# A change to a kernel

A Trainium2 kernel in Tile. Each change is traced through the code before it is run; then its result is given, and at the end why.

## The inputs

From the reference program:

~~~python
D_MODEL = 1024
BATCH = 1
SEQ = 256
DEPTH = 2
HEAD_DIM = 64
N_RWKV_HEADS = 8
D_RWKV = N_RWKV_HEADS * HEAD_DIM
N_DIFF_HEADS = 4
D_DIFF = N_DIFF_HEADS * 2 * HEAD_DIM
DECAY_LORA = 64
AAA_LORA = 64
GATE_LORA = 128
RWKV_COLS = 3 * D_RWKV + DECAY_LORA + AAA_LORA + GATE_LORA
AB_COLS = RWKV_COLS + 3 * D_DIFF
RWKV_GN_EPS = 64e-5
ROPE_THETA = 500000.0
ROPE_DIM = HEAD_DIM // 4
Q_BLOCK = 128
CHUNK = 128
GMLP_GROUPS = 8
D_GMLP = D_MODEL
D_FF = 2816
CONV_W = 3
N_AB = (DEPTH + 1) // 2
N_C = DEPTH // 2
DEEPNORM_ALPHA = (2 * DEPTH) ** 0.25
DEEPNORM_BETA = (8 * DEPTH) ** -0.25
GRID_W = 64
CTX_LEN = 256
EPS = 1e-6
NEG_BIG = -1e30
LB_FLOOR = 1e-30
N_BRANCH = 3
BRANCH_WIDTH = D_MODEL // 2
FOURIER_GROUPS = 4
FOURIER_WIDTH = BRANCH_WIDTH
FOURIER_GROUP_DIM = FOURIER_WIDTH // FOURIER_GROUPS
ATTN_HEADS = BRANCH_WIDTH // HEAD_DIM
ATTN_KV_HEADS = ATTN_HEADS // 4
ATTN_WIDTH = ATTN_HEADS * HEAD_DIM
KV_WIDTH = ATTN_KV_HEADS * HEAD_DIM
WINDOW = 128
BLOCK = 128
def setup_inputs(seed=0):
    out = dict(first_inputs(seed))
    for name, value in second_inputs(seed + 1).items():
        if name != "x":
            out[name + "_2"] = value
    return out
def setup_inputs(seed=0):
    import zlib
    import numpy as np
    out = dict(_drawn_inputs(seed))
    spreads = {}
    factors = {'ab_w2': 8.0,
     'ab_k_k': 8.0,
     'ab_k_a': 7.64,
     'ab_lnx_g': 7.168,
     'ab_lnx_b': 8.0,
     'ab_lam_q1': 4.671,
     'ab_lam_k1': 7.075,
     'ab_lam_q2': 4.602,
     'ab_lam_k2': 6.369,
     'ab_subln_g': 5.317,
     'c_b_in': 8.0,
     'c_ln_g': 6.485,
     'c_ln_b': 8.0,
     'c_b_s': 4.903,
     'ln1_b': 3.574,
     'ffn_conv_b': 8.0,
     'ln2_b': 3.637,
     'ctx_2': 3.973,
     'norm1_g_2': 8.0,
     'norm2_g_2': 4.62,
     'q_norm_g_2': 8.0,
     'k_norm_g_2': 8.0,
     'attn_sink_2': 8.0,
     'hgrn_lb_logits_2': 8.0,
     'hgrn_norm_g_2': 8.0}
    for name, (base, spread) in spreads.items():
        noise = np.random.default_rng([zlib.crc32(name.encode()), seed]).standard_normal(out[name].shape)
        drawn = base * np.exp(spread * noise) if base else spread * noise
        out[name] = __import__('jax').numpy.asarray(drawn.astype(out[name].dtype))
    for name, factor in factors.items():
        out[name] = (out[name] * factor).astype(out[name].dtype)
    return out
~~~

## The kernel

This version passes the check below. Parts that the changes do not touch are left out, as marked.

~~~python
import math
from contextlib import ExitStack
import numpy as np
import concourse.bass as bass
import concourse.tile as tile
from concourse import mybir
F32 = mybir.dt.float32
F32R = mybir.dt.float32r
U8 = mybir.dt.uint8
AF = mybir.ActivationFunctionType
ALU = mybir.AluOpType
AX = mybir.AxisListType
# ... lines 13 to 15 left out
KC = D // 128
# ... lines 17 to 44 left out
    at, o = {}, 0
    for n, c in rows:
        at[n] = (o, c)
        o += c
    return at, o
ROW_AT, NROWS = _offs(ROWS)
# ... lines 51 to 69 left out
def _consts():
# ... lines 71 to 86 left out
    same = (s // 64) == (t // 64)
    strict = (same & (s < t)).astype(f)
    incl = (same & (s <= t)).astype(f)
    cst["wmask"] = np.concatenate([strict, incl, strict, incl], 1)
    lv = [((s // (2 * b) == t // (2 * b)) & (s // b % 2 == 0) & (t // b % 2 == 1)).astype(f)
          for b in (1, 2, 4, 8, 16, 32)]
    cst["wlev"] = np.concatenate([m[:, :64] + m[:, 64:] for m in lv], 1)
    cst["ident2"] = np.concatenate([np.eye(64, dtype=f)] * 2, 0)
# ... lines 95 to 104 left out
    ar = ((tok // 64).astype(f)[:, None] * inv2).astype(f)
    ac = ((tok % 64).astype(f)[:, None] * inv2).astype(f)
    c2 = np.concatenate([np.cos(ar), np.cos(ar), np.cos(ac), np.cos(ac)], 1)
    s2 = np.concatenate([-np.sin(ar), np.sin(ar), -np.sin(ac), np.sin(ac)], 1)
# ... lines 109 to 120 left out
def _pack(i):
# ... lines 122 to 133 left out
    o["w_ab_out"] = _pack_c(i["ab_w_out"][0])
# ... lines 135 to 194 left out
class Kern:
    def __init__(self, tc, A, out, es, upto=None, dbg=None):
        self.tc, self.nc, self.A, self.out, self.es = tc, tc.nc, A, out, es
# ... lines 198 to 201 left out
        mk = lambda n, b, **k: es.enter_context(tc.tile_pool(name=n, bufs=b, **k))
        self.cp = mk("const", 1)
# ... lines 204 to 219 left out
    def ts(self, out, a, s1, s2=None, op0=ALU.mult, op1=ALU.add, eng=None):
        if s2 is None:
# ... lines 222 to 237 left out
        return self.pF.tile([128, 512], F32, name="sf")
# ... lines 239 to 264 left out
    def consts(self):
        nc, A, cp = self.nc, self.A, self.cp
        dq = nc.gpsimd
        def ld(name, src, shape, dt=F32, q=None):
            t = cp.tile(shape, dt, name=name)
# ... lines 270 to 276 left out
        self.mhalf = cp.tile([128, 1], F32, name="mhalf")
        self.pool.memset(self.mhalf, -0.5)
        self.ones = cp.tile([128, 128], F32, name="ones")
# ... lines 280 to 282 left out
        raw = self.wr.tile([128, 1024], F32, name="wraw")
        self.nc.sync.dma_start(raw[:, :n], ap)
        hi = (pool or self.wh).tile([128, 1024], F32R, name="whi")
# ... lines 286 to 291 left out
    def w_stat(self, out, hi, lo, xh, xl, nk, start=True, stop=True, k0=0):
# ... lines 293 to 298 left out
    def w_stat_steps(self, out, hi, lo, xh, xl, nk):
        for k in range(0, nk, 2):
            self.w_stat(out, hi[:, k * 128:], lo[:, k * 128:], xh, xl, 2, k == 0, k == nk - 2, k)
            yield
    def w_stat_k(self, items, xh, xl, nk=KC):
# ... lines 304 to 310 left out
    def w_mov(self, outs, hi, lo, xh, xl, nk, ncol, toks, first, last, k0=0):
# ... lines 312 to 325 left out
    def wide_gemm(self, w, cb, xh, xl):
        banks = [self.pmm(), self.pmm()]
        for kk in range(4):
            hi, lo = self.wload(w[cb * 4 + kk])
            for t in range(2):
                self.w_wide(banks[t], hi, lo, xh, xl, 2 * kk, t, kk == 0, kk == 3)
        return banks
    def nat_gemm(self, w, cb, xh, xl, toks, nh=2):
        banks = [self.pmm() for _ in range(len(toks) // 2)]
        outs = [banks[i // 2][:, (i % 2) * 256:(i % 2) * 256 + 256] for i in range(len(toks))]
        for h in range(nh):
            hi, lo = self.wload(w[cb * nh + h])
            self.w_mov(outs, hi, lo, xh, xl, 4, 256, toks, h == 0, h == nh - 1, k0=4 * h)
        return [b.rearrange("p (t c) -> p t c", t=2) for b in banks]
    def first_block(self):
        tc, nc, A = self.tc, self.nc, self.A
        with ExitStack() as es:
            mk = lambda n, b: es.enter_context(tc.tile_pool(name=n, bufs=b))
            self.fx = mk("fx", 1)
            fz = mk("fz", 1)
            self.lp = fz
            z = fz.tile([128, 2 * D], F32, name="z")
            xh = self.fx.tile([128, KC, S], F32R, name="xh")
            xl = self.fx.tile([128, KC, S], F32R, name="xl")
            with tc.tile_pool(name="xt", bufs=1) as xp:
                xraw = xp.tile([128, KC * S], F32, name="xraw")
                head = []
                for i in range(4):
                    if i % 2 == 0:
                        head.append(self.wload(A["w_rwkv"][12 + i // 2]))
                    c = slice(i * 512, i * 512 + 512)
                    nc.sync.dma_start(xraw[:, c], A["xT"][:, c])
                    self.split(xh.rearrange("p k t -> p (k t)")[:, c],
# ... lines 359 to 371 stand in the diff
            with tc.tile_pool(name="gy", bufs=1) as yp:
                yh, yl = self.gmlp(yp, xh, xl)
                rows = self.norm_rows(2)
                self.nat_out(A["w_c_out"], yh, yl, z, 0)
            xh, xl = self.layer_norm(z, "ln1", 1, rows)
            self.conv_ffn(1, xh, xl, z, self.second_setup)
            with self.norm_pool() as ap:
                self.layer_norm(z, "ln2", 1, None, ap)
                self.norm_half(ap, 0, 1, 0)
    def norm_rows(self, i):
        rows = self.lr.tile([128, 2, D], F32, name="lrow")
# ... lines 383 to 389 stand in the diff
                kk = 2 * early + i
# ... lines 391 to 396 stand in the diff
            for cb in range(2):
                for kk, (hi, lo) in zip(kks, tiles[cb]):
                    self.w_wide(banks[cb][t], hi, lo, yh, yl, 2 * kk, t, False, kk == kks[1])
                self.z_add(z, cb, t, banks[cb][t], ALPHA)
    def z_add(self, z, cb, t, ps, scale):
        zs = z[:, t * D + cb * 512:t * D + cb * 512 + 512]
        self.stt(zs, zs, scale, ps, ALU.mult, ALU.add)
    def layer_norm(self, z, nm, l, rows, final=None):
        lp = self.lp
        zv = z.rearrange("p (t g c) -> p t g c", t=2, g=2)
        if final:
            self.ss_new()
            banks = [self.pss(), self.pss(), self.psf(), self.pst()]
        else:
            banks = [self.pst(), self.pst(), self.pss(), self.pss()]
        for t in range(2):
            st = lp.tile([128, 2, 6], F32, name=f"st{t}")
            mv = lp.tile([128, 2], F32, name=f"mv{t}")
            rs = lp.tile([128, 1], F32, name=f"rs{t}")
            for g in range(2):
                self.dve.bn_stats(st[:, g], zv[:, t, g])
            self.dve.bn_aggr(mv, st)
            self.ts(rs, mv[:, 1:2], 1e-5, op0=ALU.add)
            self.rsqrt(rs, rs, 0.0)
            for h in range(2):
                v = z[:, t * D + h * 512:t * D + h * 512 + 512]
                self.ts(v, v, mv[:, 0:1], rs, ALU.subtract, ALU.mult)
                for k in range(4 * h, 4 * h + 4):
                    o = k % 2 * 256 + t * 128
                    self.tr(banks[k // 2][:, o:o + 128], z[:, t * D + k * 128:t * D + k * 128 + 128])
        if not final:
            xh = self.fx.tile([128, KC, S], F32R, name="xh")
            xl = self.fx.tile([128, KC, S], F32R, name="xl")
        for k in range(KC):
# ... lines 431 to 436 left out
            xf = lp.tile([128, S], F32, name="xf", bufs=3)
# ... lines 438 to 454 left out
    def conv_ffn(self, l, xh, xl, z, hook):
        A = self.A
        with ExitStack() as es:
            mk = lambda n, b: es.enter_context(self.tc.tile_pool(name=n, bufs=b))
            hp, gp = mk("ffh", 2), mk("ffg", 2)
            for c0, n in FF_GROUPS:
                hh = hp.tile([128, 8, S], F32R, name="hh")
                hl = hp.tile([128, 8, S], F32R, name="hl")
                for cp in range(n // 2):
                    banks = [self.pmm(), self.pmm()]
                    todo = [(v, j) for v in range(2) for j in range(2)]
                    load = lambda v, j, **k: self.wload(A[f"w_up{l}"][2 * (c0 + 2 * cp + j) + v], **k)
                    out = lambda v, j: banks[v][:, j * 256:(j + 1) * 256]
                    if c0 == 0 and cp == 0:
                        head, todo = todo[:3], todo[3:]
                        head = [(out(v, j), *load(v, j, pool=None if v else self.hw), j == 0) for v, j in head]
                        self.fill(3)
                        self.w_stat_k(head, xh, xl)
# ... lines 473 to 478 left out
                    for j in range(2):
                        c = c0 + 2 * cp + j
# ... lines 481 to 489 left out
                    sl = slice(2 * cp, 2 * cp + 2)
                    self.split(hh[:, sl], hl[:, sl], th)
                    if cp:
                        self.do_later(2)
                    if l == 0 and c0 == 8:
                        self.fill(1)
# ... lines 496 to 511 left out
    def gmlp(self, yp, xh, xl):
        A, nc = self.A, self.nc
        with ExitStack() as es:
            mk = lambda n, b: es.enter_context(self.tc.tile_pool(name=n, bufs=b))
# ... lines 516 to 528 left out
            head = [(half(banks[k // 2], k), *self.wload(A["w_c_u"][k], pool=self.hw if k < 2 else None), k % 2 == 0)
                    for k in range(3)]
            self.fill(2)
            self.w_stat_k(head, xh, xl)
# ... lines 533 to 556 left out
                self.ts(v[:, t], v[:, t], mv[:, t, 0:1], rs[:, t:t + 1], ALU.subtract, ALU.mult)
            yh = yp.tile([128, KC, S], F32R, name="yh")
            yl = yp.tile([128, KC, S], F32R, name="yl")
            def mix(kp):
                ps = self.pst()
                m = tp.tile([128, 2, 2, 128], F32, name="m")
                for j in range(2):
                    g = 2 * kp + j
                    for t in range(2):
                        self.mm(ps[:, j * 256 + t * 128:j * 256 + t * 128 + 128], v[:, t, g * 128:(g + 1) * 128], wst[:, g])
                    self.stt(m[:, j], ps[:, j * 256:j * 256 + 256].rearrange("p (t c) -> p t c", t=2),
                             self.col("c_ln_g", g), bs[:, g].unsqueeze(1).to_broadcast([128, 2, 128]), ALU.mult, ALU.add)
                sl = slice(2 * kp, 2 * kp + 2)
                mf = m.rearrange("p j t c -> p j (t c)")
                self.mul(mf, mf, uT[:, sl])
                self.split(yh[:, sl], yl[:, sl], mf)
            for k in range(3, KC):
                if k % 2 == 0 or k == 3:
                    ps = self.pmm()
                self.w_stat(half(ps, k), *self.wload(A["w_c_u"][k]), xh, xl, KC)
                gelu_u(ps, k)
                if k == 3:
                    self.do_later(4)
                if k >= 4:
                    mix(k - 4)
        return yh, yl
    def shift_mix(self, pool, bank, chunks, tag):
        n = len(chunks)
        pr = pool.tile([128, 2, S + 1], F32, name="pr")
        self.pool.memset(pr[:, :, 0:1], 0.0)
        self.act.copy(pr[:, :n, 1:], bank.rearrange("p (j t) -> p j t", j=2)[:, :n])
        d = pool.tile([128, 2, S], F32, name="d")
        self.sub(d[:, :n], pr[:, :n, 0:S], pr[:, :n, 1:])
        xs = pool.tile([128, 2, S], F32, name=tag)
# ... lines 591 to 597 stand in the diff
            wk = mk("wk", 1)
            rows = wk.tile([128, NROWS], F32, name="rows")
            row = lambda n: rows[:, ROW_AT[n][0]:ROW_AT[n][0] + ROW_AT[n][1]]
            wmask = wk.tile([128, 512], F32, name="wmask")
            wlev = wk.tile([128, 6, 64], F32, name="wlev")
            ident2 = wk.tile([128, 64], F32, name="ident2")
            rope = wk.tile([128, 2, 2, 8], F32, name="rope")
            reset = wk.tile([128, S], F32, name="reset")
            self.pool.memset(reset, 1.0)
            self.pool.memset(reset.rearrange("p (c t) -> p c t", t=64)[:, :, 0:1], 0.0)
            hc = wk.tile([128, 4, 4], F32, name="hc")
            self.ts(hc[:, 0], self.col("w0", 0, 4), 0.5)
            self.ts(hc[:, 1], self.col("a0", 0, 4), 0.5)
            self.ts(hc[:, 2], self.col("k_a", 0, 4), 0.5)
            self.ts(hc[:, 3], self.col("k_a", 0, 4), -0.5, 1.0)
            ar = wk.tile([128, 4, 2, 256], F32, name="ar")
            bt = wk.tile([128, 4, S], F32, name="bt")
            kt = wk.tile([128, 4, S], F32, name="kt")
            vn = wk.tile([128, 2, 512], F32, name="vn")
            bn = wk.tile([128, 2, 512], F32, name="bn")
            kn = wk.tile([128, 2, 512], F32, name="kn")
            gn = wk.tile([128, 2, 512], F32, name="gn")
            pend = wk.tile([128, 4, 4], F32, name="pend")
            bon = wk.tile([128, 2, 8], F32, name="bon")
            wr = A["w_rwkv"]
            def proj(chunks, tiles=(None, None)):
                ps = self.pmm()
                for j, c in enumerate(chunks):
                    hi, lo = tiles[j] or self.wload(wr[c])
                    self.w_stat(ps[:, j * 256:(j + 1) * 256], hi, lo, xh, xl, KC)
                return ps
            df = mk("df", 1)
            qT = df.tile([128, 4, S], F32, name="qT")
            kT = df.tile([128, 4, S], F32, name="kT")
            vd = df.tile([128, 2, 512], F32, name="vd")
            with ExitStack() as es2:
# ... lines 634 to 640 left out
                xsl = self.shift_mix(p1, proj((12, 13), head), (12, 13), "xsl")
# ... lines 642 to 645 left out
                for t in range(2):
                    ps = self.pst()
                    self.mm(ps, lt[:, 1, t * 128:(t + 1) * 128], wg2)
                    self.act.copy(gn[:, t], ps)
                for j in range(4):
# ... lines 651 to 668 left out
                    self.pool.tensor_copy(pend[:, j], P[:, :, 64])
# ... lines 670 to 688 left out
                    av = ar[:, j].rearrange("p t (s c i) -> p t s c i", s=2, c=2)
# ... lines 690 to 694 left out
                    self.stt(bt[:, j], a, -1.0, Pi, ALU.mult, ALU.mult)
# ... lines 696 to 698 left out
                    self.mul(kt[:, j], k2, Pi)
# ... lines 700 to 704 left out
                    self.dve.tensor_copy(bon[:, :, 2 * j:2 * j + 2],
                                         ps[:, 0:4].rearrange("p (t e) -> p t e", t=2))
                    ps = self.pss()
                    for i, src in enumerate((bt, kt)):
                        for t in range(2):
                            self.tr(ps[:, i * 256 + t * 128:i * 256 + t * 128 + 128],
                                    src[:, j, t * 128:(t + 1) * 128])
                    pv = ps.rearrange("p (i t d) -> p i t d", i=2, t=2)
                    self.act.copy(bn[:, :, js], pv[:, 0])
                    self.act.copy(kn[:, :, js], pv[:, 1])
                    if j == 0:
                        nc.sync.dma_start(rope, A["k_rope1"].rearrange("p (s t d) -> p s t d", s=2, t=2))
                    next(dp, None)
                nc.sync.dma_start(wmask, A["k_wmask"])
                nc.sync.dma_start(wlev, A["k_wlev"].rearrange("p (l t) -> p l t", l=6))
                nc.sync.dma_start(ident2, A["k_ident2"])
                nc.sync.dma_start(rows, A["rows"].partition_broadcast(128))
                self.ts(row("lnx_g"), row("lnx_g"), 8.0)
                for j in range(0, 4, 2):
                    vs = self.shift_mix(pp, proj((8 + j, 9 + j)), (8 + j, 9 + j), "kr")
                    ps = self.pss()
                    for i in range(2):
                        for t in range(2):
                            self.tr(ps[:, i * 256 + t * 128:i * 256 + t * 128 + 128],
                                    vs[:, i, t * 128:(t + 1) * 128])
                    pv = ps.rearrange("p (i t d) -> p t i d", i=2, t=2)
                    self.act.copy(vn[:, :, j * 128:j * 128 + 256].rearrange("p t (i d) -> p t i d", i=2), pv)
                for _ in dp:
                    pass
            self.dump("ar", ar)
            self.dump("bt", bt)
            self.dump("kt", kt)
            self.yh = self.fx.tile([128, KC, S], F32R, name="xh")
# ... lines 738 to 747 stand in the diff
        tp = inv.enter_context(self.tc.tile_pool(name="wt", bufs=2))
        ap_ = inv.enter_context(self.tc.tile_pool(name="wa", bufs=1))
        Ms = [[], []]
        Q = [[None, None], [None, None]]
        A0, Ts = ([[None, None], [None, None]] for _ in range(2))
        groups = [(t, g) for t in range(2) for g in range(2)]
        es_ = (slice(0, 64), slice(64, 128))
        bc = lambda ap: ap.unsqueeze(1).to_broadcast([128, 4, 64])
        v4 = lambda ps: ps[:, 0:256].rearrange("p (a b) -> p a b", a=4)
        def each(f):
            calls = [lambda i=i, e=e: f(i, e) for i in range(4) for e in es_]
            self.run_after(calls[0](), calls[1:])
        turn = 0
        for t, g in groups:
            m0 = ap_.tile([128, 4, 64], F32, name=f"m0{t}{g}")
            for jj, j in enumerate((2 * g, 2 * g + 1)):
                banks = [self.pmm(), self.pmm()] if turn % 2 else [self.pss(), self.pss()]
                turn += 1
                tk = slice(t * 128, t * 128 + 128)
                halves = list(zip(banks, es_))[::-1]
                self.mm_run([(ps[:, i * 256:i * 256 + 256], w[e, j, tk], ar[e, j, t], {})
                             for i, w in ((1, kt), (0, bt)) for ps, e in halves])
                for i, ps in enumerate(banks):
                    for e in es_:
                        self.act.copy(m0[e, 2 * jj + i], ps[e, e])
                    m = mp.tile([128, 3, 128], F32, name="M")
                    self.mul(m.rearrange("p a b -> p (a b)"), ps[:, 128:512], wmask[:, 128:512])
                    Ms[t].append(m)
            q = qp.tile([128, 4, 64], F32, name=f"Q{t}{g}")
            self.mul(q, m0, bc(wlev[:, 0]), self.pool)
            self.add(q, q, bc(ident2), self.pool)
            Q[t][g], A0[t][g] = q, m0
        for t, g in groups:
# ... lines 781 to 785 left out
        for lev in range(1, 6):
            for t, g in groups:
                q, T = Q[t][g], Ts[t][g]
                N = tp.tile([128, 4, 64], F32, name="N", bufs=3)
                self.mul(N, A0[t][g], bc(wlev[:, lev]), self.pool)
                pz = v4(self.pss())
                each(lambda i, e: self.mm(pz[e, i], N[e, i], T[e, i]))
                Z = tp.tile([128, 4, 64], F32, name="Z", bufs=3)
# ... lines 794 to 801 left out
                if g:
                    self.fill(1)
                    next(side, None)
        inv.close()
        cp = mk("wc", 2)
# ... lines 807 to 809 left out
        for t in range(2):
            ps = self.pst()
            for h in range(8):
                self.mm(ps[:, hv(h)], Ms[t][h][:, 1], vn[:, t, hv(h)])
            X0 = cp.tile([128, 512], F32, name="X0")
            self.act.copy(X0, ps)
            X0s.append(X0)
            Us.append(cp.tile([128, 512], F32, name="U"))
        states = []
        def step(t, c):
            st_prev = states[-1] if states else None
            X0, U, Qs = X0s[t], Us[t], Q[t]
            r = slice(64 * c, 64 * c + 64)
            if st_prev is not None:
                pe2 = [self.pst(), self.pst()]
                for h in range(8):
                    j, e = je(h)
                    self.mm(pe2[h % 2][r, j * 64:(j + 1) * 64], ar[e, j, t, 64 * c:64 * c + 64], st_prev[e, j])
                xv = X0[r].rearrange("p (j e v) -> p j e v", e=2, v=64)
                for e in range(2):
                    self.add(xv[:, :, e], xv[:, :, e], pe2[e][r, 0:256].rearrange("p (j v) -> p j v", j=4))
            ps = self.pst()
            for h in range(8):
                self.mm(ps[r, hv(h)], Qs[h // 4][r, h % 4], X0[r, hv(h)])
            self.act.copy(U[r], ps[r])
            if t == 1 and c == 1:
                return
            ps = self.pst()
            for i, (w, x) in enumerate(((kn[r, t], vn[r, t]), (bn[r, t], U[r]))):
                for h in range(8):
                    j, e = je(h)
                    self.mm(ps[e, j * 64:(j + 1) * 64], w[:, hv(h)], x[:, hv(h)], start=not i and h < 2,
                            stop=i == 1, skip_group_check=True)
            sn = cp.tile([128, 4, 64], F32, name="S", bufs=4)
            pv = ps[:, 0:256].rearrange("p (j v) -> p j v", j=4)
            if st_prev is not None:
                self.add(sn, st_prev, pv)
                pv = sn
            self.mul(sn, pv, pend[:, :, 2 * t + c:2 * t + c + 1].to_broadcast([128, 4, 64]))
            states.append(sn)
        o64 = lambda h: slice(h // 2 * 64, h // 2 * 64 + 64)
        def y_start(t):
            py = [self.pmm(), self.pmm()]
            for h in range(8):
                self.mm(py[h % 2][:, o64(h)], Ms[t][h][:, 2], vn[:, t, hv(h)], start=h < 2, stop=False,
                        skip_group_check=True)
            return py
        def y_mm(t, py):
            M, U = Ms[t], Us[t]
            for c in range(2):
                for h in range(8 if t or c else 0):
                    j, e = je(h)
                    self.mm(py[h % 2][64 * c:64 * c + 64, o64(h)], ar[e, j, t, 128 + 64 * c:192 + 64 * c],
# ... lines 863 to 870 stand in the diff
            for e in range(2):
                y3 = py[e][:, 0:256].rearrange("p (j v) -> p j v", j=4)
                self.dve.tensor_reduce(s8[:, e::2], y3, AX.X, ALU.add)
                self.ts(s8[:, e::2], s8[:, e::2], 1.0 / 64)
                self.sub(yv[:, e::2], y3, s8[:, e::2].unsqueeze(2).to_broadcast([128, 4, 64]))
            sq = cp.tile([128, 512], F32, name="sq")
            self.fn(sq, y, AF.Square)
            self.dve.tensor_reduce(s8, sq.rearrange("p (h v) -> p h v", h=8), AX.X, ALU.add)
            self.rsqrt(s8, s8, 64 * 64e-5)
            self.mul(yv, yv, b8(s8))
            self.mul(y, y, gn[:, t])
            self.add(y, y, bns[t])
            self.dump(f"yr{t}", y)
            return y
        bns = []
        for t in range(2):
            bv = bt[:, 2 * t:2 * t + 2].rearrange("p j t -> p (j t)")
            pin = lambda o, a, b, op: self.tc.keep_in_program_order(self.pool.tensor_tensor(o, a, b, op))
            pin(bv.rearrange("p (h v) -> p h v", h=8), vn[:, t].rearrange("p (h v) -> p h v", h=8),
                bon[:, t].unsqueeze(2).to_broadcast([128, 8, 64]), ALU.mult)
            pin(bv, bv, row("lnx_b"), ALU.add)
# ... lines 892 to 900 stand in the diff
        self.fill(3)
        y_mm(0, py)
        step(1, 0)
        self.fill(3)
        y0 = y_norm(0, py)
# ... lines 906 to 915 stand in the diff
            self.tr(ps[:, i * 128:(i + 1) * 128], y[:, i * 128:(i + 1) * 128])
        pv = ps.rearrange("p (i t) -> p i t", i=4)
        h = self.yh[:, c0:c0 + 4, t * 128:(t + 1) * 128]
        self.act.copy(h, pv)
        self.sub(self.yl[:, c0:c0 + 4, t * 128:(t + 1) * 128], pv, h.bitcast(F32))
    def diff_proj(self, df, dq, xh, xl, rope, qT, kT, vd):
        A = self.A
        for i, dst in ((0, qT), (1, kT)):
            n = dq.tile([128, 2, 512], F32, name="qn")
            for t, ps in enumerate(self.wide_gemm(A["w_diff"], i, xh, xl)):
                self.act.mul(n[:, t], ps, 0.125 if i == 0 else 1.0)
            yield
            nv = n.rearrange("p t (g d) -> p t g d", d=64)
            u1, u2 = nv[:, :, :, 0:8], nv[:, :, :, 8:16]
            cs = rope[:, 0].unsqueeze(2).to_broadcast([128, 2, 8, 8])
            sn = rope[:, 1].unsqueeze(2).to_broadcast([128, 2, 8, 8])
            tmp = dq.tile([128, 4, 2, 8, 8], F32, name="tmp")
            self.mul(tmp[:, 0], u1, cs)
            self.mul(tmp[:, 1], u2, sn)
            self.mul(tmp[:, 2], u1, sn)
            self.mul(tmp[:, 3], u2, cs)
            self.sub(u1, tmp[:, 0], tmp[:, 1])
            self.add(u2, tmp[:, 2], tmp[:, 3])
            for t in range(2):
                ps = self.pst()
                for h in range(4):
                    self.tr(ps[:, h * 128:(h + 1) * 128], n[:, t, h * 128:(h + 1) * 128])
                self.act.copy(dst[:, :, t * 128:(t + 1) * 128], ps.rearrange("p (h t) -> p h t", h=4))
            yield
        for t, ps in enumerate(self.wide_gemm(A["w_diff"], 2, xh, xl)):
            self.act.copy(vd[:, t], ps)
        yield
    def diff_attn(self, da, d1, qT, kT, vd, row):
        lr = row("lam").rearrange("p (i d) -> p i d", d=64)
# ... lines 950 to 959 left out
        self.ts(sg, row("subln"), (1.0 - lam_init) * math.sqrt(128.0))
# ... lines 961 to 966 left out
                e = slice(64 * c, 64 * c + 64)
                calls.append((pv[c][:, :nk], qT[e, h, t * 128:(t + 1) * 128], kT[e, h, :nk],
                              dict(start=True, stop=False)))
            self.mm_run(calls)
            for c in range(2):
                self.mm(pv[c][:, t * 128:nk], self.ident, self.causal, start=False, stop=True)
                self.dve.tensor_reduce(mx[:, c:c + 1], pv[c][:, :nk], AX.X, ALU.max, negate=True)
            sm = da.tile([128, 2], F32, name="sm")
            E = da.tile([128, 2, S], F32, name="E")
            for c in range(2):
                self.fn(E[:, c, :nk], pv[c][:, :nk], AF.Exp, bias=mx[:, c:c + 1], accum_out=sm[:, c:c + 1])
            self.dve.reciprocal(sm, sm)
            self.mul(sm[:, 1:2], sm[:, 1:2], nlam)
            at = da.tile([128, S], F32, name="at")
            self.ts(at[:, :nk], E[:, 0, :nk], sm[:, 0:1])
            self.stt(at[:, :nk], E[:, 1, :nk], sm[:, 1:2], at[:, :nk], ALU.mult, ALU.add)
            return at
        def values(t, h, at, po):
            nk = 128 * (t + 1)
            pt = self.pst()
            for k in range(t + 1):
                self.tr(pt[:, k * 128:(k + 1) * 128], at[:, k * 128:(k + 1) * 128])
            aT = da.tile([128, S], F32, name="aT")
            self.act.copy(aT[:, :nk], pt[:, :nk])
            for k in range(t + 1):
                self.mm(po[:, h * 128:(h + 1) * 128], aT[:, k * 128:(k + 1) * 128],
                        vd[:, k, h * 128:(h + 1) * 128], start=k == 0, stop=k == t)
        def finish(t, po):
            o = da.tile([128, 4, 128], F32, name="o", bufs=1)
            ss = da.tile([128, 4], F32, name="ssq")
            for h in range(4):
                self.fn(o[:, h], po[:, h * 128:(h + 1) * 128], AF.Square, accum_out=ss[:, h:h + 1])
            self.rsqrt(ss, ss, 128 * 1e-5)
# ... lines 1000 to 1006 stand in the diff
            if i < len(units):
                ats[i] = scores(*units[i])
            if i:
                t, h = units[i - 1]
                if h == 0:
# ... lines 1012 to 1019 stand in the diff
        t2 = cp.tile([128, KC, 2], F32, name="t2")
        self.pool.tensor_copy(c2[:, :, 0], self.col("c", 0, 8))
        self.pool.tensor_copy(c2[:, :, 1], self.col("c_ctx", 0, 8))
        self.fn(t2, c2, AF.Tanh, scale=0.5)
        self.ts(t2, t2, 0.5, 0.5)
        self.cs = cp.tile([128, KC, 32], F32, name="cs")
        self.pool.memset(self.cs, 0.0)
        self.mul(self.cs[:, :, 0:2], c2, t2)
        self.modT = [cp.tile([128, 48, 2], F32, name=f"mod{l}") for l in (0, 1)]
    def fill(self, n):
        while n and self.fillers:
            try:
                next(self.fillers[0])
                n -= 1
            except StopIteration:
                self.fillers.pop(0)
    def modulation(self, l, quads):
        for qd in quads:
            ps = self.psf()
            for k in range(KC):
                raws = []
                for i in range(2):
                    raw = self.wr.tile([128, 1024], F32, name="wraw")
                    self.nc.sync.dma_start(raw, self.A[f"w_mod{l}"][(qd * KC + k) * 2 + i])
                    raws.append(raw)
                self.mm_run([
                    (ps[32 * j:32 * j + 32], self.cs[:, k], raws[j // 2][:, (j % 2) * 512:(j % 2) * 512 + 512],
                     dict(start=k == 0, stop=k == KC - 1, skip_group_check=True)) for j in (2, 3, 0, 1)])
                if k < KC - 1:
                    yield
            m4 = self.wr.tile([128, 1024], F32, name="wraw")[:, :512]
            self.act.copy(m4, ps)
            ps = self.psf()
# ... lines 1053 to 1059 left out
            yield
    def second_setup(self):
        A, nc = self.A, self.nc
        mk = lambda n, b: self.es.enter_context(self.tc.tile_pool(name=n, bufs=b, side="right"))
        cp = mk("c2", 1)
        self.X = cp.tile([128, KC, 2 * S], F32, name="X")
        self.hh = cp.tile([128, KC, 2 * S], F32R, name="hh2")
        self.hl = cp.tile([128, KC, 2 * S], F32R, name="hl2")
        def ld(name, src, shape, dt=F32):
            t = cp.tile(shape, dt, name=name)
# ... lines 1070 to 1077 left out
        self.hmask = cp.tile([128, 7, 128], U8, name="hmask")
        with self.tc.tile_pool(name="hm", bufs=1, side="right") as hp:
# ... lines 1080 to 1083 left out
        self.g1 = cp.tile([128, 2, KC, 2], F32, name="g1")
        self.lower_bounds(cp)
# ... lines 1086 to 1090 left out
    def lower_bounds(self, cp):
        l0, l1 = self.col("lb0", 0, 8), self.col("lb1", 0, 8)
        e = cp.tile([128, 2, 8], F32, name="lbe")
        m = cp.tile([128, 8], F32, name="lbm")
# ... lines 1095 to 1100 left out
        p = cp.tile([128, 2, 8], F32, name="lbp")
        self.mul(p, e, m.unsqueeze(1).to_broadcast([128, 2, 8]))
        lb = cp.tile([128, 2, 8], F32, name="lb")
# ... lines 1104 to 1106 left out
        co = cp.tile([128, 4, 2, 8], F32, name="lbc")
# ... lines 1108 to 1114 left out
    def norm_pool(self):
        return self.tc.tile_pool(name="an", bufs=2, side="right")
    def ss_new(self):
        self.ssb, self.ssq, self.ss_open = self.pst(), [], set()
    def ss_chunk(self, ap, k, s):
        sl = slice(s * S, s * S + S)
        sq = ap.tile([128, S], F32, name=f"sq{s}", bufs=4)
# ... lines 1122 to 1134 left out
        A = ap.tile([128, KC], F32, name="A")
# ... lines 1136 to 1162 left out
    def head_gemm(self, banks, tiles, T, x_first=True):
# ... lines 1164 to 1168 left out
    def head_load(self, w):
        self.head_es = ExitStack()
        pool = self.head_es.enter_context(self.tc.tile_pool(name="hw", bufs=2, side="right"))
        return lambda: [self.wload(w[c], pool=pool if c < 2 else None) for c in range(3)]
    def res_chunks(self, l, m, T, w, xh, xl, gate, norm=None, head=None, out=None):
# ... lines 1174 to 1182 left out
        with ExitStack() as es:
            if norm:
                ap = es.enter_context(self.norm_pool())
# ... lines 1186 to 1193 left out
            for c in range(c0, KC - tail):
                if norm and not tail and c == KC - 1:
                    head = head()
# ... lines 1197 to 1202 left out
            if tail:
                head = head()
# ... lines 1205 to 1212 left out
        return head
    def layer(self, l, head=None):
        tc, A = self.tc, self.A
# ... lines 1216 to 1218 left out
        mk = lambda e, n, b, **k: e.enter_context(tc.tile_pool(name=n, bufs=b, **k))
        hh, hl = self.hh, self.hl
        with ExitStack() as es:
            es3 = ExitStack()
            tgp = mk(es, "tg", 3)
            bp = mk(es, "br", 1)
# ... lines 1225 to 1228 left out
            vn = vp.tile([128, 4, 512], F32, name="vn")
            tiles = head if l else [self.wload(A["w_gate0"][c]) for c in range(3)]
# ... lines 1231 to 1233 left out
            with ExitStack() as es1:
                right = mk(es1, "fo1", 1, side="right"), mk(es1, "fob", 2, side="right")
                with ExitStack() as es2:
# ... lines 1237 to 1240 left out
                    for cb in range(2):
                        for s, ps in enumerate(self.nat_gemm(A[f"w_i{l}"], cb, hh, hl, (0, 1, 2, 3))):
                            self.act.copy(vn[:, 2 * s:2 * s + 2, cb * 256:(cb + 1) * 256], ps)
# ... lines 1244 to 1249 left out
                    acc = mk(es3, "acc", 1, side="right").tile([128, KC, T], F32, name="acc")
                    side = self.merge(l, 0, T, brA, acc, tgp)
                    steps = 0
                    for _ in at:
                        for _ in range(2 // ns):
                            next(side, None)
                        steps += 1
                        if steps % 8 == 0:
                            self.fill(1)
                    for _ in side:
                        pass
            brA = [bp.tile([128, 4, T], F32R, name=f"brA{p}") for p in "hl"]
            with ExitStack() as es1:
                self.hgrn(l, T, es1, brA, vn, self.merge(l, 1, T, brB, acc, tgp))
            es4.close()
            mp = mk(es, "mp", 1)
# ... lines 1266 to 1268 left out
            es3.close()
            tiles = self.res_chunks(l, 2, T, A[f"w_out{l}"], *mx, lambda c, s: self.g1[:, l, c, s:s + 1], (l, 2),
                                    self.head_load(A[f"w_ff1{l}"]))
        with ExitStack() as es:
            up, rp = mk(es, "ff", 2), mk(es, "fr", 2)
            for g in range(4):
                uh = up.tile([128, KC, T], F32R, name="uh")
                ul = up.tile([128, KC, T], F32R, name="ul")
                def act(c, ps):
                    r = rp.tile([128, T], F32, name="r")
                    q = rp.tile([128, T], F32, name="q", bufs=1)
# ... lines 1280 to 1297 left out
                tiles = self.res_chunks(l, 5, T, A[f"w_ff2{l}"][g * 8:g * 8 + 8], uh, ul,
                                        lambda c, s: self.modT[l][:, 40 + c, s:s + 1],
                                        *(((1, 1), self.head_load(A["w_gate1"])) if last else ()),
                                        out=mk(es, "ot", 2) if g == 3 and l == 1 else None)
# ... lines 1302 to 1310 left out
    def attention(self, l, T, es, br):
        A, nt, tc = self.A, T // 128, self.tc
        hh, hl = self.hh, self.hl
        row = lambda n: self.rows2[:, ROW2_AT[n][0]:ROW2_AT[n][0] + ROW2_AT[n][1]]
        mk = lambda n, b: es.enter_context(tc.tile_pool(name=n, bufs=b))
        a1, ab = mk("at1", 1), mk("atb", 2)
        gq = a1.tile([128, 2, 64], F32, name="gq")
        self.ts(gq[:, 0], row(f"qn{l}"), 0.125 * 8.0)
        self.ts(gq[:, 1], row(f"kn{l}"), 8.0)
# ... lines 1320 to 1338 left out
        yield
# ... lines 1340 to 1342 left out
        for t in range(4):
# ... lines 1344 to 1346 left out
            sq = ab.tile([128, 4 * S], F32, name=f"PT{t % 2}", bufs=1)[:, 0:640].rearrange("p (h d) -> p h d", d=64)
# ... lines 1348 to 1377 left out
            yield
        sink = row(f"sink{l}")
        for s in range(T // S):
# ... lines 1381 to 1383 left out
            for j in range(4):
                PT = [ab.tile([128, 4, S], F32, name=f"PT{e}", bufs=1) for e in range(2)]
                for qt in range(2):
# ... lines 1387 to 1393 left out
                    for e, ps in enumerate(banks):
# ... lines 1395 to 1417 left out
                        if qt + e < 2:
                            yield
                po = self.pst()
                calls = []
                for k in kc:
                    for e in (1, 0):
                        r = slice(64 * e, 64 * e + 64)
                        calls.append((po[r, 0:S], va[:, k, r], PT[e][:, k], dict(start=k == kc[0], stop=k == 3)))
                self.mm_run(calls)
                sl = slice(s * S, s * S + S)
                self.act.copy(br[0][:, j, sl], po[:, 0:S])
                self.sub(br[1][:, j, sl], po[:, 0:S], br[0][:, j, sl].bitcast(F32))
                yield
    def fourier(self, l, T, f1, fb, br):
        A, nt = self.A, T // 128
# ... lines 1433 to 1436 left out
        yield
        for s in range(T // S):
            for g in range(4):
# ... lines 1440 to 1456 left out
                yield
    def hgrn(self, l, T, es, br, vn, side):
        A, nt, ns = self.A, T // 128, T // S
        hh, hl = self.hh, self.hl
        xt = (hh[:, :, :T], hl[:, :, :T])
        mk = lambda n, b: es.enter_context(self.tc.tile_pool(name=n, bufs=b))
# ... lines 1463 to 1469 left out
        def project(h, o):
            new = lambda n, shape, b=2 if l else 1: hb.tile(shape, F32, name=n, bufs=b)
            F, KT = new("F", [128, 2, 512]), new("KT", [128, 2, 2, S])
            for d in range(2):
                hi, lo = self.wload(A[f"w_h{l}"][3 * h + d])
                ps = self.pmm()
                yield from self.w_stat_steps(ps, hi, lo, hh, hl, KC)
                th = hb.tile([128, 512], F32, name="th", bufs=2)
# ... lines 1478 to 1484 left out
            yield from self.w_stat_steps(ps[:, :T], hi, lo, *xt, KC)
            th = hb.tile([128, 512], F32, name="th", bufs=2)
# ... lines 1487 to 1494 left out
            yield from self.w_stat_steps(ps[:, :T], hi, lo, *xt, KC)
# ... lines 1496 to 1503 left out
        for h in range(4):
# ... lines 1505 to 1518 left out
            for lev in range(8):
# ... lines 1520 to 1527 left out
                for s in range(2):
                    if s < ns:
                        ps = self.pss()
                        pv = ps[:, 0:S].rearrange("p (t c) -> p t c", c=128)
                        if lev < 7:
                            kc = hb.tile([128, S], F32, name="kc", bufs=2)
# ... lines 1534 to 1553 left out
                    if s and lev in (1, 3, 5, 6, 7):
                        self.fill(1)
                    else:
                        next(side, None)
# ... lines 1558 to 1560 left out
            kn = hb.tile([128, 4, 128], F32, name="kn")
            self.act.copy(kn, ps.rearrange("p (i k) -> p i k", i=4))
            hv = slice(h * 128, h * 128 + 128)
            ps = self.pst()
            for d in range(2):
                for t in range(2):
                    self.mm(ps[:, d * 128:(d + 1) * 128], kn[:, 2 * d + t], vn[:, 2 + t, hv],
# ... lines 1568 to 1570 left out
            po = self.pst()
            for t in range(nt):
                s, i = t // 2, t % 2
                o = po[:, t * 128:(t + 1) * 128]
                self.mm(o, At[:, t], vn[:, t, hv], start=True, stop=False)
                self.mm(o, Ax[:, s, 1 - i], vn[:, 2 * s + 1 - i, hv], start=False, stop=s == 1)
# ... lines 1577 to 1581 left out
            pv = po.rearrange("p (t c) -> p t c", c=128)[:, :nt]
# ... lines 1583 to 1592 left out
        for _ in side:
            pass
    def merge(self, l, n, T, br, acc, tgp, mx=None):
        A = self.A
        for c in range(KC):
            if n == 0 and c < len(self.first_gates):
                tg = self.first_gates[c]
            else:
                hi, lo = self.wload(A[f"w_gate{l}"][n * 8 + c])
                ps = self.pmm()
                yield from self.w_stat_steps(ps[:, :T], hi, lo, self.hh[:, :, :T], self.hl[:, :, :T], KC)
# ... lines 1604 to 1607 left out
            yield from self.w_stat_steps(ps[:, :T], hi, lo, *br, 4)
# ... lines 1609 to 1629 left out
    def second_block(self):
        head = None
        for l in range(2):
            if l:
                self.fill(-1)
            head = self.layer(l, head)
# ... lines 1636 to 1642 left out
def build(tc, A, out, upto=None, dbg=None):
    with ExitStack() as es:
        k = Kern(tc, A, out, es, upto, dbg)
# ... lines 1646 to 1651 left out
    A = {n: nc.dram_tensor("in_" + n, a.shape, mybir.dt.from_np(a.dtype), kind="ExternalInput").ap()
         for n, a in arrays.items()}
# ... lines 1654 to 1658 left out
~~~

## The check

Each version is built for the chip and then run in the instruction-level simulator with its race detector on. The run must end, and the outputs must be finite and agree with the reference within bounds. A version can fail by a data race, a semaphore race, a deadlock, NaN or inf, wrong values, a read of memory that it has not written, or a refusal by the build. The simulator fills memory that was never written with NaN and refuses most reads of bytes that still belong to an earlier tile. Tile gives a tile its slot at its first write; tiles of one tag take their slots in the order in which the code first writes them, while other ready work may be reordered; a deadlock over slots is found when the kernel is built.

## Change 1, to the kernel above

~~~diff
--- before.py
+++ after.py
@@ -359,13 +359,13 @@
                                xl.rearrange("p k t -> p (k t)")[:, c], xraw[:, c])
             self.modulation_setup()
             self.fillers = [self.modulation(0, range(3)), self.modulation(1, range(3))]
-            yh, yl = self.mix0(xh, xl, head)
+            yh, yl, late = self.mix0(xh, xl, head, fz.tile([128, 512], F32, name="y1"))
             nc.sync.dma_start(z, A["x"])
             self.lr = mk("lnr", 1)
             self.hw_es = ExitStack()
             self.hw = self.hw_es.enter_context(tc.tile_pool(name="hw", bufs=2, side="right"))
             rows = self.norm_rows(0)
-            self.nat_out(A["w_ab_out"], yh, yl, z)
+            self.nat_out(A["w_ab_out"], yh, yl, z, late=late)
             xh, xl = self.layer_norm(z, "ln1", 0, rows)
             rows = self.conv_ffn(0, xh, xl, z, lambda: self.norm_rows(1))
             xh, xl = self.layer_norm(z, "ln2", 0, rows)
@@ -383,7 +383,7 @@
         self.nc.sync.dma_start(rows.rearrange("p a c -> p (a c)"),
                                  self.A["lnrows"][i:i + 1].partition_broadcast(128))
         return rows
-    def nat_out(self, w, yh, yl, z, early=1):
+    def nat_out(self, w, yh, yl, z, early=1, late=None):
         banks = [[self.pmm(), self.pmm()], [self.pmm(), self.pss()]]
         for cb in range(2):
             for i in range(2):
@@ -391,6 +391,8 @@
                 hi, lo = self.wload(w[cb * 4 + kk])
                 for t in range(2):
                     self.w_wide(banks[cb][t], hi, lo, yh, yl, 2 * kk, t, i == 0, False)
+        if late:
+            late()
         kks = [2 - 2 * early + i for i in range(2)]
         tiles = [[self.wload(w[cb * 4 + kk]) for kk in kks] for cb in range(2)]
         for t in range(2):
@@ -591,7 +593,7 @@
         for j, c in enumerate(chunks):
             self.stt(xs[:, j], d[:, j], self.col("mu", c), pr[:, j, 1:], ALU.mult, ALU.add)
         return xs
-    def mix0(self, xh, xl, head):
+    def mix0(self, xh, xl, head, y1):
         A, nc, tc = self.A, self.nc, self.tc
         with ExitStack() as es:
             mk = lambda n, b, e=es: e.enter_context(tc.tile_pool(name=n, bufs=b))
@@ -738,10 +740,10 @@
             self.yl = self.fx.tile([128, KC, S], F32R, name="xl")
             with ExitStack() as es3:
                 side = self.diff_attn(mk("da", 2, es3), mk("d1", 1, es3), qT, kT, vd, row)
-                self.wkv(es3, side, ar, bt, kt, vn, bn, kn, gn, pend, bon, wmask, wlev, ident2, row)
+                late = self.wkv(es3, side, ar, bt, kt, vn, bn, kn, gn, pend, bon, wmask, wlev, ident2, row, y1)
         self.dump("yh", self.yh)
-        return self.yh, self.yl
-    def wkv(self, es, side, ar, bt, kt, vn, bn, kn, gn, pend, bon, wmask, wlev, ident2, row):
+        return self.yh, self.yl, late
+    def wkv(self, es, side, ar, bt, kt, vn, bn, kn, gn, pend, bon, wmask, wlev, ident2, row, y1):
         mk = lambda n, b: es.enter_context(self.tc.tile_pool(name=n, bufs=b))
         mp, qp = mk("wm", 16), mk("wq", 1)
         inv = ExitStack()
@@ -863,8 +865,9 @@
                             states[2 * t + c - 1][e, j], start=False, stop=False, skip_group_check=True)
             for h in range(8):
                 self.mm(py[h % 2][:, o64(h)], M[h][:, 0], U[:, hv(h)], start=False, stop=True, skip_group_check=True)
-        def y_norm(t, py):
-            y = cp.tile([128, 512], F32, name="y")
+        def y_norm(t, py, y=None):
+            if y is None:
+                y = cp.tile([128, 512], F32, name="y", bufs=1)
             yv = y.rearrange("p (h v) -> p h v", h=8)
             b8 = lambda ap: ap.unsqueeze(2).to_broadcast([128, 8, 64])
             s8 = cp.tile([128, 8], F32, name="s8")
@@ -892,9 +895,9 @@
             pin(bv, bv, gn[:, t], ALU.mult)
             pin(gn[:, t], gn[:, t], row("lnx_g"), ALU.mult)
             bns.append(bv)
+        step(0, 0)
         for _ in side:
             pass
-        step(0, 0)
         self.fill(3)
         py = y_start(0)
         step(0, 1)
@@ -906,10 +909,9 @@
         py = y_start(1)
         step(1, 1)
         y_mm(1, py)
-        self.fill(1)
         self.to_feat(y0, 0, 0)
-        y1 = y_norm(1, py)
-        self.to_feat(y1, 0, 1)
+        y1 = y_norm(1, py, y1)
+        return lambda: self.to_feat(y1, 0, 1)
     def to_feat(self, y, c0, t):
         ps = self.pst()
         for i in range(4):
@@ -1000,7 +1002,7 @@
             self.mul(o, po.rearrange("p (h d) -> p h d", h=4), ss.unsqueeze(2).to_broadcast([128, 4, 128]))
             self.mul(o, o, sg.unsqueeze(1).to_broadcast([128, 4, 128]))
             self.dump(f"yd{t}", o)
-            self.to_feat(o.rearrange("p h d -> p (h d)"), 4, t)
+            return lambda: self.to_feat(o.rearrange("p h d -> p (h d)"), 4, t)
         units = [(t, h) for t in range(2) for h in range(4)]
         ats, po = {}, None
         for i in range(len(units) + 1):
@@ -1012,8 +1014,12 @@
                     po = self.pmm()
                 values(t, h, ats.pop(i - 1), po)
                 if h == 3:
-                    finish(t, po)
+                    late = finish(t, po)
             yield
+            if i == 5:
+                late()
+        yield
+        late()
     def modulation_setup(self):
         cp = self.cp
         c2 = cp.tile([128, KC, 2], F32, name="c2")
~~~

### Trace

1. The hunks, in order.
   - `first_block`: allocates `y1`, [128,512] F32 (2 KiB per partition), in `fz`. `mix0` now also returns `late`, which goes to `nat_out`.
   - `nat_out`: calls `late()` between the first accumulation half and the second.
   - `mix0`/`wkv`: signatures and return values.
   - `y_norm`: takes an optional `y`. Tag `y` in `cp` becomes `bufs=1`.
   - `wkv`: `step(0, 0)` moves in front of the drain of `side`. One `self.fill(1)` is removed. `to_feat(y1, 0, 1)` is deferred.
   - `finish`: returns its `to_feat` as a lambda. `diff_attn` calls it at `i == 5` and, after one extra `yield`, at the end.

2. Does `nat_out` read `yh` before it is written? With `early=1`, `kk = 2 * early + i` gives 2 and 3, which are chunks 4..7. These come from `to_feat(..., 4, t)`. Both diff lambdas run inside `wkv`: t=0 at `i == 5`, and t=1 when `for _ in side` resumes the generator past its last yield. The second half has `kks` = 0, 1, which are chunks 0..3. Their t=0 part is written by `self.to_feat(y0, 0, 0)` and their t=1 part by `late()`, traced just before. No early read.

3. Does the `o` tile (`bufs=1`) survive until its lambda? `finish(0, po)` runs at i=4 and its lambda at i=5. `finish(1, po)` comes at i=8 and makes the next `o`. Each lambda closes over its own local `o`, and `late` is not rebound between i=4 and i=5. The last call runs while `es3` is open. Closed.

4. Does `y1` outlive its pool? It sits in `fz`, which stays open for all of `first_block`, and `y_norm(1, py, y1)` writes it in full through `yv[:, e::2]` for both e. The other tile, `y0`, alone uses tag `y`, so one slot is enough. `self.yh` still names the same tile when `late()` runs, since no printed line rebinds it before then. For space, `fz` grows by 2 KiB and `wc` shrinks by 2 KiB; a total cannot be formed from the printed lines.

5. `step(0, 0)` before the drain: it reads `Qs`, `X0`, `kn`, `bn`, `vn` and `pend`, all written earlier. The remaining side work touches `yh`, `yl` and the attention tiles. Its `pst` tiles are each consumed within the step. No new dependence appears.

6. `late()` inside `nat_out`: three `pmm` banks and one `pss` bank hold open groups. The transposes go to a `pst` tile, which is another bank, so no bits of the open groups are cleared. The evacuation is an ACT copy and a `sub` with one PSUM operand, as `to_feat` already does. Legal.

7. The removed `self.fill(1)`: does anything depend on how far the fillers have advanced? In `modulation`, `ps = self.psf()` is taken at the start of a quad. With KC = 1024/128 = 8, there is a yield after each of k=0..6 with `ps` open, then k=7, the copy, a second `psf` and a final yield. Each quad is thus 8 advances, and the `sf` tile is free only when the advance count is a multiple of 8. `StopIteration` costs no count, because `n -= 1` is skipped.

8. Printed advances before the end of `first_block`, old version:
   - `wkv` level loop: 5 levels x 2 groups with g=1 = 10.
   - three `self.fill(3)` = 9, plus the removed `fill(1)` = 20 so far.
   - `conv_ffn(0)`: `self.fill(3)`, then `fill(1)` for each `cp` of the group at `c0 == 8`. D_FF/128 = 22 chunks and `hh` holds 8, so a group of 8 has four trips: 3 + 4, total 27.
   - `gmlp`: `fill(2)`, total 29.
   - `conv_ffn(1)`: `fill(3)`, total 32.

   `modulation(0, range(3))` takes 24, so 32 is exactly the end of quad 0 of `modulation(1)`, with no `sf` tile held. The new total is 31: quad 0 of `modulation(1)` is suspended after k=6, with its accumulator open.

9. Who asks for `sf` next? The final `layer_norm(z, "ln2", 1, None, ap)` does: `banks = [self.pss(), self.pss(), self.psf(), self.pst()]`, after `ss_new` took another `pst`. Its transposes for k=4 and k=5 first-write that `sf` tile.

10. Is there a second `sf` slot? The tile is [128,512] F32, 2 KiB, one bank. The Trainium skill's PSUM page gives 8 banks of 2 KiB per partition. `nat_out` keeps three `pmm` tiles open at once. In code order the non-final `layer_norm` fills two `pst` and two `pss` banks for both values of t before evacuating any, so each of those likely has two. That is 3 + 2 + 2 = 7, leaving one bank for `sf`. The pool sizes themselves are left out, but this sum likely bounds them.

11. Can the held tile be freed by reordering? Its k=7 matmuls and copy are emitted only by a later `fill`, and the next printed ones are in `layer` 0. They need two `wraw` tiles that come after the `wraw` tiles of `w_gate0`, `w_i0` and others. Tiles of one tag are first written in code order. Those earlier loads must drain through `whi`/`wlo` slots whose matmuls read `hh`, which `norm_half` makes from the stalled `layer_norm`. So `layer_norm` waits for `sf`, `sf` for k=7, k=7 for `wraw`, `wraw` for weight slots, and these for `hh`. The cycle closes.

12. Could left-out fills change the residue? For the old version to avoid the same hold, its count at this point had to be a multiple of 8, or all 48 advances had to be spent. The printed sum is 32. One fewer breaks the multiple. `conv_ffn` and `gmlp` gained no fill in the diff, so nothing makes it up.

13. Is data missing as well? `modT[0]` needs 24 advances and has 31, so the values read by `norm_half` would be ready.

14. Weighing: the deferred `to_feat` calls and the moved step hold up. The removed `fill(1)` leaves the only `sf` bank held across a point that needs it, and this is a slot cycle on any schedule. The forecast is a deadlock found when the kernel is built.

Verdict before the run: it deadlocks (chance of passing: 8 in 100).

### Result

The version deadlocked.

~~~text
DeadlockException: Deadlock detected!
Tile sf_7895 (needed by I-7911, InstMatmult from kernel.py::257) is waiting for a slot of tag 'sf' (without tag= or offset=, a tile's tag is its name) of pool 'psf' (bufs=1); all of that tag's slots are held by sf_4091.
Tile whi_8285 (needed by I-8287, InstTensorCopy from kernel.py::290) is waiting for a slot of tag 'whi' (without tag= or offset=, a tile's tag is its name) of pool 'whi' (bufs=4); all of that tag's slots are held by whi_8051, whi_8057, whi_8063, whi_8231.
Tile wraw_8529 (needed by I-8530, InstDMACopy from kernel.py::284) is waiting for a slot of tag 'wraw' (without tag= or offset=, a tile's tag is its name) of pool 'wraw' (bufs=4); all of that tag's slots are held by wraw_8283, wraw_8341, wraw_8395, wraw_8475.
If the tiles on a line above must be live at the same time, raise bufs= for their tag or give some of them another tag.
  line 1661, in kernel: with tile.TileContext(nc) as tc:
~~~

## Trying a fix

Steps 7 to 11 found this fault. `sf_7895` is the final `layer_norm`'s bank, and `sf_4091` is the half-finished quad's accumulator under `bufs=1`. The `whi` and `wraw` lines are step 11's cycle. The dropped `self.fill(1)` set it off; the repair restores that advance.

~~~diff
--- before.py
+++ after.py
@@ -910,4 +910,5 @@
         step(1, 1)
         y_mm(1, py)
+        self.fill(1)
         self.to_feat(y0, 0, 0)
         y1 = y_norm(1, py, y1)
~~~

The count returns from 31 to 32 before the final `layer_norm`, so its `sf` request meets a finished quad. All earlier fill counts also match the passing version. The moved step, the `y1` tile and the deferred `to_feat` calls stay. What remains is a fault that the deadlock hid; the traced lifetimes and banks make it unlikely. Chance of passing: 90 in 100.

The patched version passed the check.

The pass confirms that the one missing advance caused the deadlock and that no second fault was hidden behind it in the check; the patched version was not run on a chip. The patch cures the fault and takes back one line of the change, the removal of `self.fill(1)`. The moved `step(0, 0)`, `y1` in `fz` and the deferred `to_feat` calls stay, and passed together; none was tested alone.

## Why change 1 failed

The rule comes from the tile pools: a tag with one slot cannot serve a second tile until the last use of the first has finished. A tile whose generator is suspended in mid-hold keeps that slot until its remaining uses, which a later `fill` emits, have finished. Tile may move ready work forward, but here those uses need `wraw` tiles, which are first written in code order, so they wait behind earlier weight loads that in turn need the stalled `layer_norm`. Before the change, the advances up to the final `layer_norm` likely ended on a quad boundary, which protected the request there. Nothing in the code enforces that boundary, so the protection still depends on the count.

On a chip. The build stops while the instructions are being ordered, so no program exists and nothing reaches a chip.

The trace in hindsight. The forecast was right. Steps 7 to 9 decided it: eight advances per quad, 32 before and 31 after, and a `psf` request in the final `layer_norm`. One count in step 11 is short: besides the two `raw` tiles for k=7, the copy into `m4` takes a third `wraw` tile, which does not change the forecast. The four trips in step 8 rest on left-out `FF_GROUPS`. Step 10 inferred the single `sf` bank because the pool sizes are left out; the message confirms it. Step 11 assumed the weight-slot chain through `wraw` and `whi`; the message prints both as full, without naming the weights. The patched version, one advance longer, settles the doubt in step 12 about unseen fills making up the difference.

To carry over. When a change removes or moves a call that advances a generator holding a single-slot tile across yields, recount the advances up to the next request for that tag. If the generator stops mid-hold there, check that its remaining uses can be issued without waiting, through data or the slots of other tags, on the work behind that request.
